# A change to a kernel

A Trainium2 kernel in Tile. Each change is traced through the code before it is run; then its result is given, and at the end why.

## The inputs

From the reference program:

~~~python
D_MODEL = 2048
BATCH = 1
SEQ = 256
DEPTH = 1
GRID_W = 64
HEAD_DIM = 128
N_HEADS = D_MODEL // HEAD_DIM
N_HEADS_NA = N_HEADS // 4
N_HEADS_DIL = N_HEADS - N_HEADS_NA
W_NA = N_HEADS_NA * HEAD_DIM
W_DIL = N_HEADS_DIL * HEAD_DIM
NA_ROWS = 8
NA_COLS = 16
NA_QCOLS = 16
NA_KCOLS = NA_QCOLS + NA_COLS
DIL_PAIRS = ((128, 1), (512, 4), (2048, 16))
D_FF = 5632
PLE_DIM = 256
ROPE_THETA = 10000.0
EPS = 1e-6
NEG = -1e30
kernel_name = "hymba_style_na_dilated_macaron_encoder"
_drawn_inputs = setup_inputs
def setup_inputs(seed: int = 0) -> dict:
    key = jax.random.key(seed)
    ks = jax.random.split(key, 24)
    D = D_MODEL
    f32 = jnp.float32
    def nrm(k, shape, scale):
        return jax.random.normal(k, shape, f32) * scale
    def gain(k):
        return 1.0 + 0.05 * jax.random.normal(k, (DEPTH, D), f32)
    return {
        "x": nrm(ks[0], (BATCH, SEQ, D), 1.0),
        "p": nrm(ks[1], (DEPTH, BATCH, SEQ, PLE_DIM), 1.0),
        "ffn1_pre_g": gain(ks[2]),
        "ffn1_w_gate": nrm(ks[3], (DEPTH, D, D_FF), D ** -0.5),
        "ffn1_w_up": nrm(ks[4], (DEPTH, D, D_FF), D ** -0.5),
        "ffn1_w_down": nrm(ks[5], (DEPTH, D_FF, D), D_FF ** -0.5),
        "ffn1_post_g": gain(ks[6]),
        "mix_pre_g": gain(ks[7]),
        "w_qkv": nrm(ks[8], (DEPTH, D, 3 * D), D ** -0.5),
        "na_rpb": nrm(ks[9], (DEPTH, N_HEADS_NA, 2 * NA_ROWS - 1, 2 * NA_COLS - 1), 0.1),
        "out_g": gain(ks[10]),
        "w_o": nrm(ks[11], (DEPTH, D, D), D ** -0.5),
        "mix_post_g": gain(ks[12]),
        "ffn2_pre_g": gain(ks[13]),
        "ffn2_w_gate": nrm(ks[14], (DEPTH, D, D_FF), D ** -0.5),
        "ffn2_w_up": nrm(ks[15], (DEPTH, D, D_FF), D ** -0.5),
        "ffn2_w_down": nrm(ks[16], (DEPTH, D_FF, D), D_FF ** -0.5),
        "ffn2_post_g": gain(ks[17]),
        "ple_pre_g": gain(ks[18]),
        "w_ple_gate": nrm(ks[19], (DEPTH, D, D), D ** -0.5),
        "w_ple_proj": nrm(ks[20], (DEPTH, PLE_DIM, D), PLE_DIM ** -0.5),
        "ple_post_g": gain(ks[21]),
    }
def setup_inputs(seed=0):
    import zlib
    import numpy as np
    out = dict(_drawn_inputs(seed))
    spreads = {}
    factors = {'ffn2_pre_g': 2.84, 'ffn2_post_g': 4.12, 'ple_pre_g': 18.896, 'ple_post_g': 3.03}
    for name, (base, spread) in spreads.items():
        noise = np.random.default_rng([zlib.crc32(name.encode()), seed]).standard_normal(out[name].shape)
        drawn = base * np.exp(spread * noise) if base else spread * noise
        out[name] = __import__('jax').numpy.asarray(drawn.astype(out[name].dtype))
    for name, factor in factors.items():
        out[name] = (out[name] * factor).astype(out[name].dtype)
    return out
~~~

## The kernel

This version passes the check below.

~~~python
from contextlib import ExitStack
import concourse.bass as bass
import concourse.tile as tile
from concourse import mybir
from concourse.masks import make_identity
from concourse._compat import with_exitstack
F32 = mybir.dt.float32
F32R = mybir.dt.float32r
AF = mybir.ActivationFunctionType
ALU = mybir.AluOpType
AX = mybir.AxisListType
PSUM = bass.MemoryType.PSUM
P = 128
D = 2048
S = 256
NT = S // P
DFF = 5632
PLE = 256
HD = 128
GW = 64
NB = 512
KB = NB // P
EPS = 1e-6
FF_GROUPS = (4, 4, 3)
SUPER = 8
MID = 3
BIG = 3.0e38
@with_exitstack
def encoder_layer(ctx: ExitStack, tc: tile.TileContext, a: dict, out: bass.AP):
    nc = tc.nc
    const = ctx.enter_context(tc.tile_pool(name="const", bufs=1))
    resid = ctx.enter_context(tc.tile_pool(name="resid", bufs=1))
    acts = ctx.enter_context(tc.tile_pool(name="acts", bufs=1))
    wpool = ctx.enter_context(tc.tile_pool(name="wpool", bufs=3))
    gpool = ctx.enter_context(tc.tile_pool(name="gpool", bufs=3))
    work = ctx.enter_context(tc.tile_pool(name="work", bufs=2))
    small = ctx.enter_context(tc.tile_pool(name="small", bufs=4))
    ps_acc = ctx.enter_context(tc.tile_pool(name="ps_acc", bufs=4, space=PSUM))
    ps_tr = ctx.enter_context(tc.tile_pool(name="ps_tr", bufs=2, space=PSUM))
    ps_o = ctx.enter_context(tc.tile_pool(name="ps_o", bufs=2, space=PSUM))
    ident = const.tile([P, P], F32, name="ident")
    make_identity(nc, ident)
    mhalf = const.tile([P, 16], F32, name="mhalf")
    nc.gpsimd.memset(mhalf, -0.5)
    def load_pairs(w, r0, nk, c0, g):
        pairs = []
        for k0 in range(0, nk, 4):
            n = min(4, nk - k0)
            raw = wpool.tile([P, 4, NB], F32, name="raw", bufs=3)
            rows_ = w[r0 + k0 * P : r0 + (k0 + n) * P, c0 : c0 + NB]
            raw_loads.append(nc.sync.dma_start(raw[:, :n], rows_.rearrange("(k p) n -> p k n", p=P)))
            for j in range(0, n, 2):
                wh = wpool.tile([P, 2, NB], F32R, name="wh", bufs=7)
                wl = wpool.tile([P, 2, NB], F32R, name="wl", bufs=7)
                if g is None:
                    nc.scalar.copy(wh, raw[:, j : j + 2])
                    nc.vector.tensor_tensor(wl, raw[:, j : j + 2], wh.bitcast(F32), op=ALU.subtract)
                else:
                    for i in range(min(2, n - j)):
                        k = r0 // P + k0 + j + i
                        nc.scalar.activation(wh[:, i], raw[:, j + i], AF.Copy, scale=g[:, k : k + 1])
                        nc.vector.scalar_tensor_tensor(
                            wl[:, i], raw[:, j + i], g[:, k : k + 1], wh[:, i].bitcast(F32),
                            op0=ALU.mult, op1=ALU.subtract,
                        )
                pairs.append((wh, wl))
        return pairs
    later, raw_loads = [], []
    def product(
        acc, lhs, w, r0, c0, g=None, first=True, last=True, steps=None, ahead=None, mid=None, jobs=True
    ):
        nk = len(lhs)
        s0 = 0
        for n in steps or [nk % SUPER] * (nk % SUPER > 0) + [SUPER] * (nk // SUPER):
            if ahead is not None:
                ahead(s0)
            pairs = load_pairs(w, r0 + s0 * P, n, c0, g)
            for t in range(NT):
                tok = slice(t * P, (t + 1) * P)
                for k in range(n):
                    if mid is not None and t == NT - 1 and s0 + n == nk and k == n - MID:
                        mid()
                    wh, wl = pairs[k // 2]
                    xh, xl = lhs[s0 + k]
                    lead = first and s0 + k == 0
                    tail = last and s0 + k == nk - 1
                    nc.tensor.matmul(acc[t], xh[:, tok], wh[:, k % 2], start=lead, stop=False)
                    nc.tensor.matmul(acc[t], xl[:, tok], wh[:, k % 2], start=False, stop=False)
                    nc.tensor.matmul(acc[t], xh[:, tok], wl[:, k % 2], start=False, stop=tail)
            s0 += n
            if jobs:
                for job in later:
                    job()
                later.clear()
    def accs(name):
        return [ps_acc.tile([P, NB], F32, name=f"{name}{t}", tag="acc") for t in range(NT)]
    def gain(g, c0, name):
        t = gpool.tile([P, NB], F32, name=name, tag="gain")
        nc.sync.dma_start(t, bass.AP(tensor=g.tensor, offset=g.offset + c0, ap=[[0, P], [1, NB]]))
        return t
    def rsqrt_mean(v, n, scale):
        m = small.tile([P, 1], F32, name="m")
        r = small.tile([P, 1], F32, name="r", bufs=30)
        c = scale * scale
        nc.vector.tensor_reduce(m, v, axis=AX.X, op=ALU.add)
        nc.gpsimd.tensor_scalar(m, m, c / n, c * EPS, op0=ALU.mult, op1=ALU.add)
        nc.gpsimd.tensor_tensor(r, m, mhalf[:, :1], op=ALU.pow)
        return r
    def squares(x, acc_col):
        sq = work.tile([P, NB], F32, name="sq", tag="sq")
        nc.scalar.activation(sq, x, AF.Square, accum_out=acc_col)
    def transposed_split(x, hi, lo, t):
        tr = ps_tr.tile([P, KB, P], F32, name="tr", tag="tr")
        for k in range(KB):
            nc.tensor.transpose(tr[:, k], x[:, k * P : (k + 1) * P], ident)
        tok = slice(t * P, (t + 1) * P)
        nc.scalar.copy(hi[:, :, tok], tr)
        nc.vector.tensor_tensor(lo[:, :, tok], tr, hi[:, :, tok].bitcast(F32), op=ALU.subtract)
    def new_split(pool, name, bufs):
        hi = pool.tile([P, KB, S], F32R, name=f"{name}_h", tag=f"{name}_h", bufs=bufs)
        lo = pool.tile([P, KB, S], F32R, name=f"{name}_l", tag=f"{name}_l", bufs=bufs)
        return hi, lo
    def rows(blocks):
        return [(hi[:, k], lo[:, k]) for hi, lo in blocks for k in range(KB)]
    h = resid.tile([P, NT, D], F32, name="h")
    row_g = const.tile([P, 5, D // P], F32, name="row_g")
    nc.sync.dma_start(row_g, a["row_gT"].rearrange("p (i k) -> p i k", i=5))
    xT = a["xT"].rearrange("(k p) s -> p k s", p=P)
    x_blocks = [new_split(acts, "u", D // NB) for _ in range(D // NB)]
    def load_x(k):
        if k % 2:
            return
        hi, lo = (u[:, k % KB : k % KB + 2] for u in x_blocks[k // KB])
        xb = work.tile([P, 2, S], F32, name="xb", tag="hg")
        nc.sync.dma_start(xb, xT[:, k : k + 2])
        nc.scalar.copy(hi, xb)
        nc.vector.tensor_tensor(lo, xb, hi.bitcast(F32), op=ALU.subtract)
    def load_h(k):
        t = k // KB - NT
        if t < 0:
            return
        with tc.issue_after(raw_loads[-1].ins):
            nc.sync.dma_start(h[:, t], a["x"][t * P : (t + 1) * P])
    def prenorm_factor(t):
        ss = small.tile([P, D // NB], F32, name="ssh")
        for b in range(D // NB):
            squares(h[:, t, b * NB : (b + 1) * NB], ss[:, b : b + 1])
        return rsqrt_mean(ss, D, 1.0)
    def residual(fg, ssf, scale, blocks, rs):
        blocks += [new_split(acts, "u", D // NB) for _ in range(D // NB)]
        r = []
        for b0 in range(0, D // NB, 2):
            for t in range(NT):
                if b0 == 0:
                    r.append(rsqrt_mean(ssf[t], D, scale))
                for b in range(b0, b0 + 2):
                    cols = slice(b * NB, (b + 1) * NB)
                    nc.vector.scalar_tensor_tensor(
                        h[:, t, cols], fg[:, t, cols], r[t], h[:, t, cols], op0=ALU.mult, op1=ALU.add
                    )
                    transposed_split(h[:, t, cols], *blocks[b], t)
                yield
        later.append(lambda: rs.extend(prenorm_factor(t) for t in range(NT)))
    def square_sums():
        return [small.tile([P, D // NB], F32, name="ssf") for _ in range(NT)]
    def swiglu(pool, f, ssf, res, blocks, rs, g_pre, w_gate, w_up, w_down, g_post):
        lhs = rows(blocks)
        f0 = 0
        for gi, ng in enumerate(FF_GROUPS):
            hid = []
            for nb in range(f0, f0 + ng):
                gate, up = accs("gate"), accs("up")
                gs = []
                def gate_out():
                    for t in range(NT):
                        s = pool.tile([P, NB], F32, name="sig")
                        nc.scalar.activation(s, gate[t], AF.Sigmoid, scale=rs[t])
                        y = pool.tile([P, NB], F32, name="gs", bufs=3)
                        nc.vector.scalar_tensor_tensor(
                            y, gate[t], rs[t], s, op0=ALU.mult, op1=ALU.mult
                        )
                        gs.append(y)
                if rs is None:
                    steps = [1, 1] + [2] * 7
                    product(gate, lhs, w_gate, 0, nb * NB, g=g_pre, steps=steps, ahead=load_x)
                    product(up, lhs, w_up, 0, nb * NB, g=g_pre, steps=[4] * 4, ahead=load_h)
                    rs = [prenorm_factor(t) for t in range(NT)]
                    gate_out()
                else:
                    product(gate, lhs, w_gate, 0, nb * NB, g=g_pre)
                    gate_out()
                    product(up, lhs, w_up, 0, nb * NB, g=g_pre)
                split = new_split(pool, "hid", 4)
                for t in range(NT):
                    y = pool.tile([P, NB], F32, name="hm")
                    nc.vector.scalar_tensor_tensor(y, up[t], rs[t], gs[t], op0=ALU.mult, op1=ALU.mult)
                    later.append(lambda y=y, split=split, t=t: transposed_split(y, *split, t))
                hid.append(split)
            last = gi == len(FF_GROUPS) - 1
            hrows = rows(hid)
            for b in range(D // NB):
                gp = gain(g_post, b * NB, "g_post") if last else None
                acc = accs("down")
                def down_out(t):
                    f_t = f[:, t, b * NB : (b + 1) * NB]
                    if gi == 0:
                        nc.scalar.copy(f_t, acc[t])
                    else:
                        nc.vector.tensor_tensor(f_t, f_t, acc[t], op=ALU.add)
                    if last:
                        squares(f_t, ssf[t][:, b : b + 1])
                        nc.vector.tensor_tensor(f_t, f_t, gp, op=ALU.mult)
                def mid():
                    down_out(0)
                    if last and b == D // NB - 1:
                        next(res)
                product(acc, hrows, w_down, f0 * NB, b * NB, mid=mid)
                down_out(1)
            f0 += ng
    with tc.tile_pool(name="ffn1", bufs=2) as pool:
        f = pool.tile([P, NT, D], F32, name="f", bufs=1)
        ssf, u_blocks, u_rs = square_sums(), [], []
        res = residual(f, ssf, 2.0, u_blocks, u_rs)
        swiglu(
            pool, f, ssf, res, x_blocks, None, row_g[:, 0],
            a["ffn1_w_gate"], a["ffn1_w_up"], a["ffn1_w_down"], a["ffn1_post_g"],
        )
        list(res)
    rs = u_rs
    mix = ctx.enter_context(ExitStack())
    pool = mix.enter_context(tc.tile_pool(name="mix", bufs=1))
    with ExitStack() as att:
        mconst = att.enter_context(tc.tile_pool(name="mconst", bufs=1))
        attn = att.enter_context(tc.tile_pool(name="attn", bufs=1))
        dil_bias = mconst.tile([P, NT, S], F32, name="dil_bias")
        nc.sync.dma_start(dil_bias, a["dil_bias"].rearrange("(t p) k -> p t k", p=P))
        na_mask = attn.tile([P, NT, S], F32, name="na_mask", tag="y", bufs=2)
        nc.sync.dma_start(na_mask, a["na_mask"].rearrange("(t p) k -> p t k", p=P))
        na_bias = [
            pool.tile([P, KB, S], F32, name="na_bias", tag=f"hid_{x}", bufs=4) for x in "hl"
        ]
        for t in range(NT):
            nc.sync.dma_start(na_bias[t], a["na_bias"][t * P : (t + 1) * P].rearrange("p (h k) -> p h k", h=KB))
            mask = na_mask[:, t].unsqueeze(1).broadcast_to([P, KB, S])
            nc.vector.tensor_tensor(na_bias[t], na_bias[t], mask, op=ALU.add)
        rope = mconst.tile([P, NT, 2, HD], F32, name="rope")
        nc.sync.dma_start(rope, a["rope"].rearrange("(t p) c d -> p t c d", p=P))
        lhs = rows(u_blocks)
        rq = []
        def query_factor():
            for t in range(NT):
                r = small.tile([P, 1], F32, name="rq", bufs=2)
                nc.vector.tensor_scalar(r, rs[t], HD**-0.5, 0.0, op0=ALU.mult, op1=ALU.add)
                rq.append(r)
        later.append(query_factor)
        def heads_transposed(acc, fac, rotate, name):
            hi, lo = (attn.tile([P, KB, S], F32R, name=f"{name}_{x}") for x in "hl")
            def turn(y, t):
                tr = ps_tr.tile([P, KB, P], F32, name="tr", tag="tr")
                for k in range(KB):
                    nc.tensor.transpose(tr[:, k], y[:, k].rearrange("p a d -> p (a d)"), ident)
                tok = slice(t * P, (t + 1) * P)
                nc.scalar.copy(hi[:, :, tok], tr)
                nc.vector.tensor_tensor(lo[:, :, tok], tr, hi[:, :, tok].bitcast(F32), op=ALU.subtract)
            for t in range(NT):
                y = attn.tile([P, KB, 2, HD // 2], F32, name="y", tag="y", bufs=2)
                src = acc[t].rearrange("p (h a d) -> p h a d", a=2, d=HD // 2)
                if rotate:
                    z = work.tile([P, KB, 2, HD // 2], F32, name="z", tag="sq")
                    cos = rope[:, t, 0].unsqueeze(1).broadcast_to([P, KB, HD])
                    nsin = rope[:, t, 1, : HD // 2].unsqueeze(1).broadcast_to([P, KB, HD // 2])
                    sin = rope[:, t, 1, HD // 2 :].unsqueeze(1).broadcast_to([P, KB, HD // 2])
                    nc.vector.scalar_tensor_tensor(
                        y.rearrange("p h a d -> p h (a d)"), acc[t].rearrange("p (h d) -> p h d", d=HD),
                        fac[t], cos, op0=ALU.mult, op1=ALU.mult,
                    )
                    nc.vector.scalar_tensor_tensor(
                        z[:, :, 0], src[:, :, 1], fac[t], nsin, op0=ALU.mult, op1=ALU.mult
                    )
                    nc.vector.scalar_tensor_tensor(
                        z[:, :, 1], src[:, :, 0], fac[t], sin, op0=ALU.mult, op1=ALU.mult
                    )
                    nc.vector.tensor_tensor(y, y, z, op=ALU.add)
                else:
                    nc.scalar.activation(y, src, AF.Copy, scale=fac[t])
                later.append(lambda y=y, t=t: turn(y, t))
            return hi, lo
        def attend(qT, kT, v, bias, o_split):
            for t in range(NT):
                tok = slice(t * P, (t + 1) * P)
                o = ps_o.tile([P, KB, HD], F32, name="o")
                den = small.tile([P, KB], F32, name="den")
                for h0 in range(0, KB, 2):
                    sc = ps_tr.tile([P, 2, S], F32, name="sc", tag="tr")
                    pr = attn.tile([P, 2, S], F32, name="pr", bufs=2)
                    for j in range(2):
                        hh = h0 + j
                        for i, (x, y) in enumerate(((0, 0), (1, 0), (0, 1))):
                            nc.tensor.matmul(
                                sc[:, j], qT[x][:, hh, tok], kT[y][:, hh], start=i == 0, stop=i == 2
                            )
                    for j in range(2):
                        hh = h0 + j
                        sb = attn.tile([P, S], F32, name="sb", bufs=2)
                        nmax = small.tile([P, 1], F32, name="nmax")
                        nc.vector.tensor_tensor_reduce(
                            sb, sc[:, j], bias(t, hh), -1.0, BIG,
                            op0=ALU.add, op1=ALU.min, accum_out=nmax,
                        )
                        nc.scalar.activation(
                            pr[:, j], sb, AF.Exp, bias=nmax, scale=-1.0, accum_out=den[:, hh : hh + 1]
                        )
                    pt = ps_tr.tile([P, 2, NT, P], F32, name="pt", tag="tr")
                    for j in range(2):
                        for kt in range(NT):
                            nc.tensor.transpose(pt[:, j, kt], pr[:, j, kt * P : (kt + 1) * P], ident)
                    pts = attn.tile([P, 2, NT, P], F32, name="pts", bufs=2)
                    nc.scalar.copy(pts, pt)
                    for j in range(2):
                        hh = h0 + j
                        for kt in range(NT):
                            nc.tensor.matmul(
                                o[:, hh], pts[:, j, kt], v[:, kt, hh * HD : (hh + 1) * HD],
                                start=kt == 0, stop=kt == NT - 1,
                            )
                sq = work.tile([P, KB, HD], F32, name="sq", tag="sq")
                nc.scalar.activation(sq, o, AF.Square)
                ss = small.tile([P, KB], F32, name="sso")
                nc.vector.tensor_reduce(ss, sq, axis=AX.X, op=ALU.add)
                d2 = small.tile([P, KB], F32, name="d2")
                nc.vector.scalar_tensor_tensor(d2, den, HD * EPS, den, op0=ALU.mult, op1=ALU.mult)
                nc.vector.tensor_tensor(ss, ss, d2, op=ALU.add)
                nc.vector.tensor_scalar(ss, ss, 1.0 / HD, 0.0, op0=ALU.mult, op1=ALU.add)
                ro = small.tile([P, KB], F32, name="ro")
                nc.gpsimd.tensor_tensor(ro, ss, mhalf[:, :KB], op=ALU.pow)
                on = work.tile([P, KB, HD], F32, name="on", tag="hg")
                nc.vector.tensor_tensor(
                    on, o, ro.unsqueeze(2).broadcast_to([P, KB, HD]), op=ALU.mult
                )
                on = on.rearrange("p h d -> p (h d)")
                later.append(lambda on=on, t=t: transposed_split(on, *o_split, t))
        w_na, w_dil = 4 * HD, 12 * HD
        o_blocks = []
        for g in range(4):
            if g == 0:
                c = (0, w_na, 2 * w_na)
            else:
                c = tuple(3 * w_na + i * w_dil + (g - 1) * NB for i in range(3))
            acc = accs("q")
            product(acc, lhs, a["w_qkv"], 0, c[0], g=row_g[:, 1])
            qT = heads_transposed(acc, rq, g > 0, "qT")
            acc = accs("k")
            product(acc, lhs, a["w_qkv"], 0, c[1], g=row_g[:, 1])
            kT = heads_transposed(acc, rs, g > 0, "kT")
            acc = accs("v")
            product(acc, lhs, a["w_qkv"], 0, c[2], g=row_g[:, 1])
            v = attn.tile([P, NT, NB], F32, name="v")
            for t in range(NT):
                nc.scalar.activation(v[:, t], acc[t], AF.Copy, scale=rs[t])
            o_split = new_split(pool, "hid", 4)
            if g == 0:
                bias = lambda t, hh: na_bias[t][:, hh]
            else:
                bias = lambda t, hh: dil_bias[:, t]
            attend(qT, kT, v, bias, o_split)
            o_blocks.append(o_split)
    lhs = rows(o_blocks)
    pool2 = mix.enter_context(tc.tile_pool(name="mix_f", bufs=1))
    f = pool2.tile([P, NT, D], F32, name="f")
    ssf, u_blocks, rs = square_sums(), [], []
    res = residual(f, ssf, 1.0, u_blocks, rs)
    early = 12
    def mix_out(b, acc, t, gp):
        squares(acc[t], ssf[t][:, b : b + 1])
        nc.vector.tensor_tensor(f[:, t, b * NB : (b + 1) * NB], acc[t], gp, op=ALU.mult)
    started = []
    for b in range(2):
        acc = accs("mo")
        product(acc, lhs[:early], a["w_o"], 0, b * NB, g=row_g[:, 4], last=False, jobs=b > 0)
        started.append(acc)
    for b in range(D // NB):
        gp = gain(a["mix_post_g"], b * NB, "g_post")
        acc = started[b] if b < 2 else accs("mo")
        def mid():
            mix_out(b, acc, 0, gp)
            if b == D // NB - 1:
                next(res)
        k0 = early if b < 2 else 0
        product(acc, lhs[k0:], a["w_o"], k0 * P, b * NB, g=row_g[:, 4], first=k0 == 0, mid=mid)
        mix_out(b, acc, 1, gp)
    list(res)
    mix.close()
    ffn2 = ctx.enter_context(ExitStack())
    f_pool = ffn2.enter_context(tc.tile_pool(name="f2", bufs=1, side="right"))
    p_h = work.tile([P, PLE // P, S], F32R, name="p_h", tag="hg")
    p_l = work.tile([P, PLE // P, S], F32R, name="p_l", tag="hg")
    with tc.tile_pool(name="ffn2", bufs=2) as pool:
        pT = pool.tile([P, PLE // P, S], F32, name="pT", tag="hm")
        nc.sync.dma_start(pT, a["pT"].rearrange("(k p) s -> p k s", p=P))
        nc.scalar.copy(p_h, pT)
        nc.vector.tensor_tensor(p_l, pT, p_h.bitcast(F32), op=ALU.subtract)
        f = f_pool.tile([P, NT, D], F32, name="f")
        ssf, ple_blocks, ple_rs = square_sums(), [], []
        res = residual(f, ssf, 2.0, ple_blocks, ple_rs)
        swiglu(
            pool, f, ssf, res, u_blocks, rs, row_g[:, 2],
            a["ffn2_w_gate"], a["ffn2_w_up"], a["ffn2_w_down"], a["ffn2_post_g"],
        )
    pool = ctx.enter_context(tc.tile_pool(name="ple", bufs=1))
    p_rows = [(p_h[:, k], p_l[:, k]) for k in range(PLE // P)]
    pp = []
    for b in range(D // NB):
        acc = accs("pp")
        product(acc, p_rows, a["w_ple_proj"], 0, b * NB)
        for t in range(NT):
            y = pool.tile([P, NB], F32, name="pp", bufs=NT * D // NB)
            nc.scalar.copy(y, acc[t])
            pp.append(y)
    list(res)
    ffn2.close()
    rs = ple_rs
    lhs = rows(ple_blocks)
    z = pool.tile([P, NT, D], F32, name="z")
    ssz = square_sums()
    for b in range(D // NB):
        cols = slice(b * NB, (b + 1) * NB)
        gp = gain(a["ple_post_g"], b * NB, "g_post")
        acc = accs("pg")
        product(acc, lhs, a["w_ple_gate"], 0, b * NB, g=row_g[:, 3])
        for t in range(NT):
            s = pool.tile([P, NB], F32, name="sig", bufs=2)
            nc.scalar.activation(s, acc[t], AF.Sigmoid, scale=rs[t])
            nc.vector.tensor_tensor(s, s, pp[b * NT + t], op=ALU.mult)
            squares(s, ssz[t][:, b : b + 1])
            nc.vector.tensor_tensor(z[:, t, cols], s, gp, op=ALU.mult)
    for t in range(NT):
        r = rsqrt_mean(ssz[t], D, 1.0)
        for b in range(D // NB):
            cols = slice(b * NB, (b + 1) * NB)
            nc.vector.scalar_tensor_tensor(
                z[:, t, cols], z[:, t, cols], r, h[:, t, cols], op0=ALU.mult, op1=ALU.add
            )
            nc.sync.dma_start(out[t * P : (t + 1) * P, cols], z[:, t, cols])
def _shape_constants():
    import numpy as np
    inv = np.float32(10000.0) ** (-np.arange(0, HD, 2, dtype=np.float32) / np.float32(HD))
    ang = np.arange(S, dtype=np.float32)[:, None] * inv.astype(np.float32)[None, :]
    cos, sin = np.cos(ang).astype(np.float32), np.sin(ang).astype(np.float32)
    rope = np.stack([cos, cos, -sin, sin], axis=1).reshape(S, 2, HD)
    i, j = np.arange(S)[:, None], np.arange(S)[None, :]
    count = np.zeros((S, S), np.int64)
    for window, dil in ((128, 1), (512, 4), (2048, 16)):
        reach = window // (2 * dil)
        count += ((i - j) % dil == 0) & (np.abs(i // dil - j // dil) <= reach)
    dil_bias = np.where(count > 0, np.log(np.maximum(count, 1)), -1e30).astype(np.float32)
    qc, kc = np.arange(S)[:, None] % GW, np.arange(S)[None, :] % GW
    q0 = np.clip(qc - 8, 0, GW - 16)
    na_mask = np.where((kc >= q0) & (kc < q0 + 16), 0.0, -1e30).astype(np.float32)
    return {"rope": rope, "dil_bias": dil_bias, "na_mask": na_mask}
def _bias_rows(rpb):
    import numpy as np
    i, j = np.arange(S)[:, None], np.arange(S)[None, :]
    dr = j // GW - i // GW + 7
    dc = np.clip(j % GW - i % GW + 15, 0, 30)
    return rpb[:, dr, dc].transpose(1, 0, 2).reshape(S, -1)
_WEIGHTS = [
    "ffn1_w_gate", "ffn1_w_up", "ffn1_w_down", "w_qkv", "w_o",
    "ffn2_w_gate", "ffn2_w_up", "ffn2_w_down", "w_ple_gate", "w_ple_proj",
]
_ROW_GAINS = ["ffn1_pre_g", "mix_pre_g", "ffn2_pre_g", "ple_pre_g", "out_g"]
_GAINS = ["ffn1_post_g", "mix_post_g", "ffn2_post_g", "ple_post_g"]
def kernel(**inputs):
    import numpy as np
    import concourse.bacc as bacc
    from concourse.bass_utils import run_bass_kernel_spmd
    x = np.asarray(inputs["x"])[0]
    arrays = {
        "x": x,
        "xT": x.T,
        "pT": np.asarray(inputs["p"])[0, 0].T,
        "row_gT": np.concatenate(
            [np.asarray(inputs[n])[0].reshape(D // P, P).T for n in _ROW_GAINS], axis=1
        ),
        "na_bias": _bias_rows(np.asarray(inputs["na_rpb"])[0]),
    }
    for name in _WEIGHTS + _GAINS:
        arrays[name] = np.asarray(inputs[name])[0]
    arrays.update(_shape_constants())
    arrays = {k: np.ascontiguousarray(v) for k, v in arrays.items()}
    nc = bacc.Bacc("TRN2", target_bir_lowering=False, num_devices=1, dynamic_dma_scratch_size=2048)
    aps = {
        k: nc.dram_tensor(f"in_{k}", v.shape, mybir.dt.from_np(v.dtype), kind="ExternalInput").ap()
        for k, v in arrays.items()
    }
    out = nc.dram_tensor("out", (S, D), F32, kind="ExternalOutput").ap()
    with tile.TileContext(nc) as tc:
        encoder_layer(tc, aps, out)
    r = run_bass_kernel_spmd(nc, [{f"in_{k}": v for k, v in arrays.items()}], core_ids=[0])
    return r.results[0]["out"].reshape(1, S, D)
~~~

## The check

Each version is built for the chip and then run in the instruction-level simulator with its race detector on. The run must end, and the outputs must be finite and agree with the reference within bounds. A version can fail by a data race, a semaphore race, a deadlock, NaN or inf, wrong values, a read of memory that it has not written, or a refusal by the build. The simulator fills memory that was never written with NaN and refuses most reads of bytes that still belong to an earlier tile. Tile gives a tile its slot at its first write; tiles of one tag take their slots in the order in which the code first writes them, while other ready work may be reordered; a deadlock over slots is found when the kernel is built.

## Change 1, to the kernel above

~~~diff
--- before.py
+++ after.py
@@ -21,7 +21,7 @@
 NB = 512
 KB = NB // P
 EPS = 1e-6
-FF_GROUPS = (4, 4, 3)
+FF_GROUPS = (3, 3, 3, 2)
 SUPER = 8
 MID = 3
 BIG = 3.0e38
@@ -32,66 +32,128 @@
     resid = ctx.enter_context(tc.tile_pool(name="resid", bufs=1))
     acts = ctx.enter_context(tc.tile_pool(name="acts", bufs=1))
     wpool = ctx.enter_context(tc.tile_pool(name="wpool", bufs=3))
-    gpool = ctx.enter_context(tc.tile_pool(name="gpool", bufs=3))
+    gpool = ctx.enter_context(tc.tile_pool(name="gpool", bufs=1))
     work = ctx.enter_context(tc.tile_pool(name="work", bufs=2))
     small = ctx.enter_context(tc.tile_pool(name="small", bufs=4))
-    ps_acc = ctx.enter_context(tc.tile_pool(name="ps_acc", bufs=4, space=PSUM))
+    ps_acc = ctx.enter_context(tc.tile_pool(name="ps_acc", bufs=6, space=PSUM))
     ps_tr = ctx.enter_context(tc.tile_pool(name="ps_tr", bufs=2, space=PSUM))
-    ps_o = ctx.enter_context(tc.tile_pool(name="ps_o", bufs=2, space=PSUM))
     ident = const.tile([P, P], F32, name="ident")
     make_identity(nc, ident)
     mhalf = const.tile([P, 16], F32, name="mhalf")
     nc.gpsimd.memset(mhalf, -0.5)
-    def load_pairs(w, r0, nk, c0, g):
-        pairs = []
+    def load_rows(w, r0, n, c0, pool=wpool, bufs=3):
+        raw = pool.tile([P, 4, NB], F32, name="raw", bufs=bufs)
+        rows_ = w[r0 : r0 + n * P, c0 : c0 + NB]
+        raw_loads.append(nc.sync.dma_start(raw[:, :n], rows_.rearrange("(k p) n -> p k n", p=P)))
+        return raw
+    def split(raw):
+        n = raw.shape[1]
+        wh = wpool.tile([P, 2, NB], F32R, name="wh", bufs=6)
+        wl = wpool.tile([P, 2, NB], F32R, name="wl", bufs=6)
+        nc.scalar.copy(wh[:, :n], raw)
+        nc.vector.tensor_tensor(wl[:, :n], raw, wh[:, :n].bitcast(F32), op=ALU.subtract)
+        return [(wh[:, i], wl[:, i]) for i in range(n)]
+    def load_parts(w, r0, nk, c0):
+        parts = []
         for k0 in range(0, nk, 4):
             n = min(4, nk - k0)
-            raw = wpool.tile([P, 4, NB], F32, name="raw", bufs=3)
-            rows_ = w[r0 + k0 * P : r0 + (k0 + n) * P, c0 : c0 + NB]
-            raw_loads.append(nc.sync.dma_start(raw[:, :n], rows_.rearrange("(k p) n -> p k n", p=P)))
+            raw = load_rows(w, r0 + k0 * P, n, c0)
             for j in range(0, n, 2):
-                wh = wpool.tile([P, 2, NB], F32R, name="wh", bufs=7)
-                wl = wpool.tile([P, 2, NB], F32R, name="wl", bufs=7)
-                if g is None:
-                    nc.scalar.copy(wh, raw[:, j : j + 2])
-                    nc.vector.tensor_tensor(wl, raw[:, j : j + 2], wh.bitcast(F32), op=ALU.subtract)
-                else:
-                    for i in range(min(2, n - j)):
-                        k = r0 // P + k0 + j + i
-                        nc.scalar.activation(wh[:, i], raw[:, j + i], AF.Copy, scale=g[:, k : k + 1])
-                        nc.vector.scalar_tensor_tensor(
-                            wl[:, i], raw[:, j + i], g[:, k : k + 1], wh[:, i].bitcast(F32),
-                            op0=ALU.mult, op1=ALU.subtract,
-                        )
-                pairs.append((wh, wl))
-        return pairs
-    later, raw_loads = [], []
+                parts += split(raw[:, j : min(j + 2, n)])
+        return parts
+    def mac(acc, xs, parts, first=False, last=False):
+        for i, ((xh, xl), (wh, wl)) in enumerate(zip(xs, parts)):
+            lead, tail = first and i == 0, last and i == len(parts) - 1
+            nc.tensor.matmul(acc, xh, wh, start=lead, stop=False)
+            nc.tensor.matmul(acc, xl, wh, start=False, stop=False)
+            nc.tensor.matmul(acc, xh, wl, start=False, stop=tail)
+    def of_tile(lhs, t):
+        tok = slice(t * P, (t + 1) * P)
+        return [(hi[:, tok], lo[:, tok]) for hi, lo in lhs]
+    later, raw_loads, ffn_pool = [], [], [None]
     def product(
-        acc, lhs, w, r0, c0, g=None, first=True, last=True, steps=None, ahead=None, mid=None, jobs=True
+        acc, lhs, w, r0, c0, first=True, last=True, steps=None, ahead=None, mid=None, jobs=True
     ):
         nk = len(lhs)
         s0 = 0
         for n in steps or [nk % SUPER] * (nk % SUPER > 0) + [SUPER] * (nk // SUPER):
             if ahead is not None:
                 ahead(s0)
-            pairs = load_pairs(w, r0 + s0 * P, n, c0, g)
+            parts = load_parts(w, r0 + s0 * P, n, c0)
             for t in range(NT):
-                tok = slice(t * P, (t + 1) * P)
-                for k in range(n):
-                    if mid is not None and t == NT - 1 and s0 + n == nk and k == n - MID:
-                        mid()
-                    wh, wl = pairs[k // 2]
-                    xh, xl = lhs[s0 + k]
-                    lead = first and s0 + k == 0
-                    tail = last and s0 + k == nk - 1
-                    nc.tensor.matmul(acc[t], xh[:, tok], wh[:, k % 2], start=lead, stop=False)
-                    nc.tensor.matmul(acc[t], xl[:, tok], wh[:, k % 2], start=False, stop=False)
-                    nc.tensor.matmul(acc[t], xh[:, tok], wl[:, k % 2], start=False, stop=tail)
+                xs = of_tile(lhs[s0 : s0 + n], t)
+                lead, tail = first and s0 == 0, last and s0 + n == nk
+                cut = n - MID if mid is not None and t == NT - 1 and s0 + n == nk else 0
+                if cut > 0:
+                    mac(acc[t], xs[:cut], parts[:cut], first=lead)
+                    lead = False
+                if mid is not None and t == NT - 1 and s0 + n == nk:
+                    mid()
+                cut = max(cut, 0)
+                mac(acc[t], xs[cut:], parts[cut:], first=lead, last=tail)
             s0 += n
             if jobs:
-                for job in later:
-                    job()
-                later.clear()
+                run_later()
+    def run_later():
+        for job in later:
+            job()
+        later.clear()
+    def pair_product(lhs, sums, wa, ca, wb, cb):
+        a11, a12 = of_tile(lhs[:2], 0), of_tile(lhs[2:4], 0)
+        a22 = of_tile(lhs[2:4], 1)
+        s1, s2, s3, s4 = sums
+        nk = len(lhs)
+        def bank(x):
+            return ps_acc.tile([P, NB], F32, name=f"pair_{x}", tag="acc")
+        def part(name):
+            return ffn_pool[0].tile([P, NB], F32, name=name, tag="part", bufs=6)
+        def add(out_, x, y):
+            nc.vector.tensor_tensor(out_, x, y, op=ALU.add)
+        def rest(w, k, c, accs_, first=False, last=False):
+            parts = load_parts(w, k * P, 4, c)
+            for t, acc in accs_:
+                mac(acc, of_tile(lhs[k : k + 4], t), parts, first=first, last=last)
+        ra = load_rows(wa, 0, 4, ca, pool=ffn_pool[0], bufs=2)
+        rb = load_rows(wb, 0, 4, cb, pool=ffn_pool[0], bufs=2)
+        x = bank("x")
+        mac(x, a11, split(ra[:, :2]), first=True, last=True)
+        p1 = part("p1")
+        nc.scalar.copy(p1, x)
+        add(ra[:, :2], ra[:, :2], rb[:, :2])
+        x = bank("x")
+        mac(x, s1, split(ra[:, :2]), first=True, last=True)
+        r5 = part("r5")
+        nc.scalar.copy(r5, x)
+        v, z = bank("v"), bank("z")
+        rest(wb, 4, cb, [(1, v), (0, z)], first=True)
+        run_later()
+        add(ra[:, :2], ra[:, :2], rb[:, 2:])
+        x = bank("x")
+        mac(x, s2, split(ra[:, :2]), first=True, last=True)
+        w_ = part("w")
+        add(w_, x, p1)
+        mac(z, s4, split(rb[:, 2:]))
+        add(rb[:, 2:], rb[:, :2], rb[:, 2:])
+        rest(wb, 8, cb, [(1, v), (0, z)])
+        x = bank("x")
+        mac(x, s3, split(rb[:, 2:]), first=True, last=True)
+        v_ = part("v")
+        add(v_, x, w_)
+        nc.vector.tensor_tensor(w_, r5, w_, op=ALU.subtract)
+        nc.vector.tensor_tensor(r5, r5, v_, op=ALU.subtract)
+        y, x = bank("y"), bank("x")
+        mac(y, a12, split(ra[:, 2:]), first=True)
+        add(ra[:, :2], ra[:, :2], ra[:, 2:])
+        rest(wb, 12, cb, [(1, v), (0, z)], last=True)
+        add(r5, v, r5)
+        add(w_, z, w_)
+        mac(x, a22, split(ra[:, :2]), first=True)
+        for k in (4, 8, 12):
+            rest(wa, k, ca, [(0, y), (1, x)], last=k == 12)
+        assert nk == 16
+        add(p1, y, p1)
+        add(v_, x, v_)
+        return (p1, v_), (w_, r5)
     def accs(name):
         return [ps_acc.tile([P, NB], F32, name=f"{name}{t}", tag="acc") for t in range(NT)]
     def gain(g, c0, name):
@@ -109,13 +171,33 @@
     def squares(x, acc_col):
         sq = work.tile([P, NB], F32, name="sq", tag="sq")
         nc.scalar.activation(sq, x, AF.Square, accum_out=acc_col)
-    def transposed_split(x, hi, lo, t):
+    def transposed_split(x, hi, lo, t, g=None, tag="sq"):
         tr = ps_tr.tile([P, KB, P], F32, name="tr", tag="tr")
         for k in range(KB):
             nc.tensor.transpose(tr[:, k], x[:, k * P : (k + 1) * P], ident)
         tok = slice(t * P, (t + 1) * P)
+        if g is not None:
+            y = work.tile([P, KB, P], F32, name="y_g", tag=tag)
+            nc.vector.tensor_tensor(y, tr, g.unsqueeze(2).broadcast_to([P, KB, P]), op=ALU.mult)
+            tr = y
         nc.scalar.copy(hi[:, :, tok], tr)
         nc.vector.tensor_tensor(lo[:, :, tok], tr, hi[:, :, tok].bitcast(F32), op=ALU.subtract)
+        return tr
+    def token_sums(a11, a12, a21, a22):
+        hi, lo = (
+            acts.tile([P, 2, 2, 2, P], F32R, name=f"sums_{x}", tag=f"sums_{x}") for x in "hl"
+        )
+        y = [work.tile([P, 2, 2, P], F32, name="y_s", tag="sq") for _ in range(2)]
+        nc.vector.tensor_tensor(y[0][:, 0], a21, a22, op=ALU.subtract)
+        nc.vector.tensor_tensor(y[0][:, 1], y[0][:, 0], a11, op=ALU.subtract)
+        nc.vector.tensor_tensor(y[1][:, 0], a11, a21, op=ALU.subtract)
+        nc.vector.tensor_tensor(y[1][:, 1], a12, y[0][:, 1], op=ALU.add)
+        for i in range(2):
+            nc.scalar.copy(hi[:, i], y[i])
+            nc.vector.tensor_tensor(lo[:, i], y[i], hi[:, i].bitcast(F32), op=ALU.subtract)
+        return [
+            [(hi[:, i, j, k], lo[:, i, j, k]) for k in range(2)] for i in range(2) for j in range(2)
+        ]
     def new_split(pool, name, bufs):
         hi = pool.tile([P, KB, S], F32R, name=f"{name}_h", tag=f"{name}_h", bufs=bufs)
         lo = pool.tile([P, KB, S], F32R, name=f"{name}_l", tag=f"{name}_l", bufs=bufs)
@@ -127,14 +209,20 @@
     nc.sync.dma_start(row_g, a["row_gT"].rearrange("p (i k) -> p i k", i=5))
     xT = a["xT"].rearrange("(k p) s -> p k s", p=P)
     x_blocks = [new_split(acts, "u", D // NB) for _ in range(D // NB)]
+    x_first = []
     def load_x(k):
         if k % 2:
             return
         hi, lo = (u[:, k % KB : k % KB + 2] for u in x_blocks[k // KB])
         xb = work.tile([P, 2, S], F32, name="xb", tag="hg")
         nc.sync.dma_start(xb, xT[:, k : k + 2])
-        nc.scalar.copy(hi, xb)
-        nc.vector.tensor_tensor(lo, xb, hi.bitcast(F32), op=ALU.subtract)
+        xg = work.tile([P, 2, S], F32, name="xg", tag="y0" if k < KB else "sq")
+        g = row_g[:, 0, k : k + 2]
+        nc.vector.tensor_tensor(xg, xb, g.unsqueeze(2).broadcast_to([P, 2, S]), op=ALU.mult)
+        nc.scalar.copy(hi, xg)
+        nc.vector.tensor_tensor(lo, xg, hi.bitcast(F32), op=ALU.subtract)
+        if k < KB:
+            x_first.append(xg)
     def load_h(k):
         t = k // KB - NT
         if t < 0:
@@ -146,9 +234,9 @@
         for b in range(D // NB):
             squares(h[:, t, b * NB : (b + 1) * NB], ss[:, b : b + 1])
         return rsqrt_mean(ss, D, 1.0)
-    def residual(fg, ssf, scale, blocks, rs):
+    def residual(fg, ssf, scale, blocks, rs, g, sums=None):
         blocks += [new_split(acts, "u", D // NB) for _ in range(D // NB)]
-        r = []
+        r, y0 = [], []
         for b0 in range(0, D // NB, 2):
             for t in range(NT):
                 if b0 == 0:
@@ -158,44 +246,56 @@
                     nc.vector.scalar_tensor_tensor(
                         h[:, t, cols], fg[:, t, cols], r[t], h[:, t, cols], op0=ALU.mult, op1=ALU.add
                     )
-                    transposed_split(h[:, t, cols], *blocks[b], t)
+                    y = transposed_split(
+                        h[:, t, cols], *blocks[b], t, g[:, b * KB : (b + 1) * KB],
+                        tag="y0" if b == 0 else "sq",
+                    )
+                    if b == 0:
+                        y0.append(y)
                 yield
+        if sums is not None:
+            later.append(lambda: sums.extend(token_sums(*(y[:, i : i + 2] for y in y0 for i in (0, 2)))))
         later.append(lambda: rs.extend(prenorm_factor(t) for t in range(NT)))
     def square_sums():
         return [small.tile([P, D // NB], F32, name="ssf") for _ in range(NT)]
-    def swiglu(pool, f, ssf, res, blocks, rs, g_pre, w_gate, w_up, w_down, g_post):
+    def swiglu(pool, f, ssf, res, blocks, rs, sums, w_gate, w_up, w_down, g_post):
         lhs = rows(blocks)
+        ffn_pool[0] = pool
         f0 = 0
+        def gated(x, t):
+            s = pool.tile([P, NB], F32, name="sig", bufs=1)
+            nc.scalar.activation(s, x, AF.Sigmoid, scale=rs[t])
+            y = pool.tile([P, NB], F32, name="gs", bufs=3)
+            nc.vector.scalar_tensor_tensor(y, x, rs[t], s, op0=ALU.mult, op1=ALU.mult)
+            return y
         for gi, ng in enumerate(FF_GROUPS):
             hid = []
             for nb in range(f0, f0 + ng):
-                gate, up = accs("gate"), accs("up")
-                gs = []
-                def gate_out():
-                    for t in range(NT):
-                        s = pool.tile([P, NB], F32, name="sig")
-                        nc.scalar.activation(s, gate[t], AF.Sigmoid, scale=rs[t])
-                        y = pool.tile([P, NB], F32, name="gs", bufs=3)
-                        nc.vector.scalar_tensor_tensor(
-                            y, gate[t], rs[t], s, op0=ALU.mult, op1=ALU.mult
-                        )
-                        gs.append(y)
-                if rs is None:
-                    steps = [1, 1] + [2] * 7
-                    product(gate, lhs, w_gate, 0, nb * NB, g=g_pre, steps=steps, ahead=load_x)
-                    product(up, lhs, w_up, 0, nb * NB, g=g_pre, steps=[4] * 4, ahead=load_h)
-                    rs = [prenorm_factor(t) for t in range(NT)]
-                    gate_out()
+                c0 = nb * NB
+                if nb > 0:
+                    gate, up = pair_product(lhs, sums, w_gate, c0, w_up, c0)
+                    gs = [gated(gate[t], t) for t in range(NT)]
                 else:
-                    product(gate, lhs, w_gate, 0, nb * NB, g=g_pre)
-                    gate_out()
-                    product(up, lhs, w_up, 0, nb * NB, g=g_pre)
-                split = new_split(pool, "hid", 4)
+                    gate, up = accs("gate"), accs("up")
+                    if rs is None:
+                        steps = [1, 1] + [2] * 7
+                        product(gate, lhs, w_gate, 0, c0, steps=steps, ahead=load_x)
+                        a1, a2 = x_first
+                        half = [slice(t * P, (t + 1) * P) for t in range(NT)]
+                        sums += token_sums(*(x[:, :, h_] for h_ in half for x in (a1, a2)))
+                        product(up, lhs, w_up, 0, c0, steps=[4] * 4, ahead=load_h)
+                        rs = [prenorm_factor(t) for t in range(NT)]
+                        gs = [gated(gate[t], t) for t in range(NT)]
+                    else:
+                        product(gate, lhs, w_gate, 0, c0)
+                        gs = [gated(gate[t], t) for t in range(NT)]
+                        product(up, lhs, w_up, 0, c0)
+                split_ = new_split(pool, "hid", 3)
                 for t in range(NT):
-                    y = pool.tile([P, NB], F32, name="hm")
+                    y = up[t] if nb > 0 else pool.tile([P, NB], F32, name="hm", tag="part", bufs=6)
                     nc.vector.scalar_tensor_tensor(y, up[t], rs[t], gs[t], op0=ALU.mult, op1=ALU.mult)
-                    later.append(lambda y=y, split=split, t=t: transposed_split(y, *split, t))
-                hid.append(split)
+                    later.append(lambda y=y, s_=split_, t=t: transposed_split(y, *s_, t))
+                hid.append(split_)
             last = gi == len(FF_GROUPS) - 1
             hrows = rows(hid)
             for b in range(D // NB):
@@ -214,15 +314,15 @@
                     down_out(0)
                     if last and b == D // NB - 1:
                         next(res)
-                product(acc, hrows, w_down, f0 * NB, b * NB, mid=mid)
+                product(acc, hrows, w_down, f0 * NB, b * NB, steps=[KB] * ng, mid=mid)
                 down_out(1)
             f0 += ng
     with tc.tile_pool(name="ffn1", bufs=2) as pool:
         f = pool.tile([P, NT, D], F32, name="f", bufs=1)
         ssf, u_blocks, u_rs = square_sums(), [], []
-        res = residual(f, ssf, 2.0, u_blocks, u_rs)
+        res = residual(f, ssf, 2.0, u_blocks, u_rs, row_g[:, 1])
         swiglu(
-            pool, f, ssf, res, x_blocks, None, row_g[:, 0],
+            pool, f, ssf, res, x_blocks, None, [],
             a["ffn1_w_gate"], a["ffn1_w_up"], a["ffn1_w_down"], a["ffn1_post_g"],
         )
         list(res)
@@ -285,10 +385,10 @@
                     nc.scalar.activation(y, src, AF.Copy, scale=fac[t])
                 later.append(lambda y=y, t=t: turn(y, t))
             return hi, lo
-        def attend(qT, kT, v, bias, o_split):
+        def attend(qT, kT, v, bias, o_split, g):
             for t in range(NT):
                 tok = slice(t * P, (t + 1) * P)
-                o = ps_o.tile([P, KB, HD], F32, name="o")
+                o = ps_acc.tile([P, KB, HD], F32, name="o", tag="acc")
                 den = small.tile([P, KB], F32, name="den")
                 for h0 in range(0, KB, 2):
                     sc = ps_tr.tile([P, 2, S], F32, name="sc", tag="tr")
@@ -338,7 +438,7 @@
                     on, o, ro.unsqueeze(2).broadcast_to([P, KB, HD]), op=ALU.mult
                 )
                 on = on.rearrange("p h d -> p (h d)")
-                later.append(lambda on=on, t=t: transposed_split(on, *o_split, t))
+                later.append(lambda on=on, t=t: transposed_split(on, *o_split, t, g))
         w_na, w_dil = 4 * HD, 12 * HD
         o_blocks = []
         for g in range(4):
@@ -347,13 +447,13 @@
             else:
                 c = tuple(3 * w_na + i * w_dil + (g - 1) * NB for i in range(3))
             acc = accs("q")
-            product(acc, lhs, a["w_qkv"], 0, c[0], g=row_g[:, 1])
+            product(acc, lhs, a["w_qkv"], 0, c[0])
             qT = heads_transposed(acc, rq, g > 0, "qT")
             acc = accs("k")
-            product(acc, lhs, a["w_qkv"], 0, c[1], g=row_g[:, 1])
+            product(acc, lhs, a["w_qkv"], 0, c[1])
             kT = heads_transposed(acc, rs, g > 0, "kT")
             acc = accs("v")
-            product(acc, lhs, a["w_qkv"], 0, c[2], g=row_g[:, 1])
+            product(acc, lhs, a["w_qkv"], 0, c[2])
             v = attn.tile([P, NT, NB], F32, name="v")
             for t in range(NT):
                 nc.scalar.activation(v[:, t], acc[t], AF.Copy, scale=rs[t])
@@ -362,13 +462,13 @@
                 bias = lambda t, hh: na_bias[t][:, hh]
             else:
                 bias = lambda t, hh: dil_bias[:, t]
-            attend(qT, kT, v, bias, o_split)
+            attend(qT, kT, v, bias, o_split, row_g[:, 4, g * KB : (g + 1) * KB])
             o_blocks.append(o_split)
     lhs = rows(o_blocks)
     pool2 = mix.enter_context(tc.tile_pool(name="mix_f", bufs=1))
     f = pool2.tile([P, NT, D], F32, name="f")
-    ssf, u_blocks, rs = square_sums(), [], []
-    res = residual(f, ssf, 1.0, u_blocks, rs)
+    ssf, u_blocks, u_sums, rs = square_sums(), [], [], []
+    res = residual(f, ssf, 1.0, u_blocks, rs, row_g[:, 2], u_sums)
     early = 12
     def mix_out(b, acc, t, gp):
         squares(acc[t], ssf[t][:, b : b + 1])
@@ -376,7 +476,7 @@
     started = []
     for b in range(2):
         acc = accs("mo")
-        product(acc, lhs[:early], a["w_o"], 0, b * NB, g=row_g[:, 4], last=False, jobs=b > 0)
+        product(acc, lhs[:early], a["w_o"], 0, b * NB, last=False, jobs=b > 0)
         started.append(acc)
     for b in range(D // NB):
         gp = gain(a["mix_post_g"], b * NB, "g_post")
@@ -386,7 +486,7 @@
             if b == D // NB - 1:
                 next(res)
         k0 = early if b < 2 else 0
-        product(acc, lhs[k0:], a["w_o"], k0 * P, b * NB, g=row_g[:, 4], first=k0 == 0, mid=mid)
+        product(acc, lhs[k0:], a["w_o"], k0 * P, b * NB, first=k0 == 0, mid=mid)
         mix_out(b, acc, 1, gp)
     list(res)
     mix.close()
@@ -395,15 +495,15 @@
     p_h = work.tile([P, PLE // P, S], F32R, name="p_h", tag="hg")
     p_l = work.tile([P, PLE // P, S], F32R, name="p_l", tag="hg")
     with tc.tile_pool(name="ffn2", bufs=2) as pool:
-        pT = pool.tile([P, PLE // P, S], F32, name="pT", tag="hm")
+        pT = pool.tile([P, PLE // P, S], F32, name="pT", tag="part", bufs=6)
         nc.sync.dma_start(pT, a["pT"].rearrange("(k p) s -> p k s", p=P))
         nc.scalar.copy(p_h, pT)
         nc.vector.tensor_tensor(p_l, pT, p_h.bitcast(F32), op=ALU.subtract)
         f = f_pool.tile([P, NT, D], F32, name="f")
         ssf, ple_blocks, ple_rs = square_sums(), [], []
-        res = residual(f, ssf, 2.0, ple_blocks, ple_rs)
+        res = residual(f, ssf, 2.0, ple_blocks, ple_rs, row_g[:, 3])
         swiglu(
-            pool, f, ssf, res, u_blocks, rs, row_g[:, 2],
+            pool, f, ssf, res, u_blocks, rs, u_sums,
             a["ffn2_w_gate"], a["ffn2_w_up"], a["ffn2_w_down"], a["ffn2_post_g"],
         )
     pool = ctx.enter_context(tc.tile_pool(name="ple", bufs=1))
@@ -426,7 +526,7 @@
         cols = slice(b * NB, (b + 1) * NB)
         gp = gain(a["ple_post_g"], b * NB, "g_post")
         acc = accs("pg")
-        product(acc, lhs, a["w_ple_gate"], 0, b * NB, g=row_g[:, 3])
+        product(acc, lhs, a["w_ple_gate"], 0, b * NB)
         for t in range(NT):
             s = pool.tile([P, NB], F32, name="sig", bufs=2)
             nc.scalar.activation(s, acc[t], AF.Sigmoid, scale=rs[t])
@@ -487,7 +587,7 @@
         arrays[name] = np.asarray(inputs[name])[0]
     arrays.update(_shape_constants())
     arrays = {k: np.ascontiguousarray(v) for k, v in arrays.items()}
-    nc = bacc.Bacc("TRN2", target_bir_lowering=False, num_devices=1, dynamic_dma_scratch_size=2048)
+    nc = bacc.Bacc("TRN2", target_bir_lowering=False, num_devices=1, dynamic_dma_scratch_size=512)
     aps = {
         k: nc.dram_tensor(f"in_{k}", v.shape, mybir.dt.from_np(v.dtype), kind="ExternalInput").ap()
         for k, v in arrays.items()
~~~

### Trace

1. Hunks in order.
- `FF_GROUPS` becomes (3,3,3,2), sum 11.
- `gpool` goes to 1 buffer, `ps_acc` to 6, and `ps_o` goes.
- `load_pairs` becomes `load_rows`/`split`/`load_parts`/`mac`, with `wh`/`wl` at 6 slots and no gain.
- `product` is rewritten over parts.
- `pair_product` is new: ffn-pool tags "raw" (2) and "part" (6), banks of "acc".
- `transposed_split` gets `g`; `token_sums` is new (`sums_h`, `sums_l`).
- `load_x` applies the gain (tags "y0", "sq").
- `residual` gets `g` and `sums`; `swiglu` is rebuilt, `hid` at 3.
- `attend` puts `o` in "acc" and passes a gain.
- Callers drop `g=`; DMA scratch goes to 512.

2. Are the PSUM banks enough? `ps_acc` has one tag of 6 banks and `ps_tr` has one tag of 2, so 8 in all. `o` is [P,4,128] fp32 = 2048 bytes, one bank.

3. SBUF in bytes per partition, FFN phase.
- const: 512+64+320 = 896. `h`: 16384.
- acts: 8×4096 + 2×4096 = 40960.
- wpool: 3×8192 + 12×4096 = 73728. gpool: 2048.
- work: "sq", "hg", "y0", each 2×2048 = 12288.
- small: 64 tiles of 32 = 2048. Subtotal 148352.
- ffn: `f` 16384, raw 16384, part 12288, sig 2048, gs 6144, hid 24576 = 77824.

Total 226176, plus 512 scratch = 226688, against 224 KiB = 229376, so 2688 spare. The mix phase adds 32768+38912 = 71680, giving 220032. The SBUF page gives 224 KiB active, and the 16 KiB carveout is what the scratch argument sets here: the old mix phase already held 220032, above 208 KiB. The sum fits, though narrowly; any further reserve by the builder is not printed.

4. Is the gain applied exactly once? It moves from weight rows to activations. `row_g[:, i, k]` is indexed by channel block k. `residual` slices `g[:, b*KB:(b+1)*KB]` for block b, and `load_x` takes `row_g[:, 0, k:k+2]`. Indices per consumer: qkv 1, ffn2 2, ple 3, `w_o` 4 sliced by head group. `h` is untouched, so `prenorm_factor` still sums raw squares. In `attend`, the lambda captures parameter `g`, a slice fixed per call. Hidden blocks and `p_rows` pass no gain, as their products had none.

5. Does `product` keep start and stop right? With nk=16 and steps 8,8: the last step at t=1 has cut=5; the first `mac` call has lead False, then `mid()`, then three parts with last=True. With nk=4 (`w_o` tail), cut=1. The down product has steps 4,4,4 (4,4 for ng=2) and cut=1 only on the last. With n=1 (first gate steps), `split` fills `wh[:, :1]` and returns one part, so the unwritten half is never read. At most four `wh` are live in an 8-step, against 6 slots.

6. The algebra of `pair_product`. A is tokens × k halves; B11=`ra[:, :2]`, B21=`ra[:, 2:]`, B12=`rb[:, :2]`, B22=`rb[:, 2:]`. `token_sums` gives s1=A21−A22, s2=s1−A11, s3=A11−A21, s4=A12+s2.
- p1=A11·B11; r5=s1(B11+B12); w=p1+s2(B11+B12+B22); v_=w+s3(B12+B22).
- C11=p1+A12·B21: the code's `add(p1, y, p1)`.
- C12 should be r5−w+s4·B22. Coefficients: r5−w = −A11B11+s1B11+s1B12−s2B11−s2B12−s2B22. With s1−s2=A11 this is A11B12−s2B22; adding s4B22 leaves A11B12+A12B22. Correct.
- C22=r5−v_ = A11B12−s2B22−s3B12−s3B22. A11−s3=A21 and −(s2+s3)=A22, so A21B12+A22B22. Correct.
- C21=v_+A22(B11+B12+B22+B21): v_ = A11B11+s2(B11+B12+B22)+s3(B12+B22); the B11 coefficient is A11+s2+A22=A21, B12 is s2+s3+A22=0, B22 likewise 0, B21 is A22. Correct.

7. Are the in-place weights read before being overwritten? `split(rb[:, 2:])` for s4 precedes `add(rb[:, 2:], …)`; `ra[:, :2]` takes B12, then B22 from the still raw `rb[:, 2:]`, then B21. Each order holds, and Tile orders the overlapping accesses.

8. Remaining k rows: `rest` at 4, 8, 12 serves both tokens. v and z start at 4 with first=True and stop at 12; s4 joins z without start. y starts with a12 and x with a22, both stopping at k==12. Each group has its own bank, so a start clears no neighbour. Return order (p1, v_) is gate tokens 0 and 1, (w_, r5) is up 0 and 1.

9. Do the sums arrive in the right halves? For ffn1 `x_first` gets xg at k=0 and 2, and the call yields a11,a12,a21,a22. In `residual` the comprehension gives t0 k01, t0 k23, t1 k01, t1 k23, the same. Both "y0" tiles live until `token_sums` and there are two slots. In ffn2 the closure in `later` runs inside the first gate product (nb=0), before nb=1 reads `sums`; `rs` is filled in the same run, before `gated`.

10. "part" slots: after a pair, p1, v_ (gate) and w_, r5 (up) exist. `gated` ends the first two. The next pair writes p1 and r5 into the remaining two of six; `run_later()` then reads the old up tiles before `w_` is written. The nb=0 `hm` and `pT` use the same 2048-byte size. Never above six live.

11. Other slots in code order. "acc": v, z, y, x plus a finished x at most; four `started` banks plus two for `mo`. "sq": `token_sums` holds two, and nothing else of that tag is written until it ends. "sig" at 1: each is consumed before the next t. "gain" at 1: both `down_out` calls (or both `mix_out`) read `gp` before the next `gain`. `hid` at 3: last-block transposes run after the down product's first step, before step ng−1 reads them; for ng=2 hid[0] ran in the second pair and hid[1] is read at step 1. New groups write `hid` after the down reads.

12. Operands: `transposed_split` with `g` has one PSUM input plus SBUF; `add(w_, x, p1)` likewise. F32R matmul operands are all written as F32R by copy or subtract. GpSimd gets no PSUM. No DMA is issued from GpSimd, so the small scratch serves none of these transfers.

13. Weighing: algebra, flags and slot lifetimes all close. The riskiest new access is the read of the up tiles in "part" by the deferred transposes, closed by `run_later()` standing before `w_ = part("w")` with six slots. What stays open is the 2688-byte SBUF margin; rounding of the sums should stay far inside tolerance with hi/lo products. The forecast is a pass, with a build refusal for space as the next likeliest.

Verdict before the run: it passes the check (chance of passing: 84 in 100).

### Result

The version passed the check. It also gave the right result on a Trainium2 chip.

## Why change 1 passed

A near version deadlocked:

~~~text
DeadlockException: Deadlock detected!
Tile g_post_13641 (needed by I-13642, InstDMACopy from kernel.py::155) is waiting for a slot of tag 'gain' of pool 'gpool' (bufs=1); all of that tag's slots are held by g_post_13547.
Tile y_s_8779 (needed by I-8781, InstTensorTensor from kernel.py::185) is waiting for a slot of tag 'hg' of pool 'work' (bufs=2); all of that tag's slots are held by p_h_8693, p_l_8694.
Tile raw_9240 (needed by I-9241, InstDMACopy from kernel.py::47) is waiting for a slot of tag 'raw' (without tag= or offset=, a tile's tag is its name) of pool 'wpool' (bufs=4); all of that tag's slots are held by raw_9035, raw_9037, raw_9139, raw_9196.
[cut]
~~~

From that version to this one (the hunks that bear on the fault; 3 others are left out):

~~~diff
--- before.py
+++ after.py
@@ -42,6 +42,6 @@
     mhalf = const.tile([P, 16], F32, name="mhalf")
     nc.gpsimd.memset(mhalf, -0.5)
-    def load_rows(w, r0, n, c0):
-        raw = wpool.tile([P, 4, NB], F32, name="raw", bufs=4)
+    def load_rows(w, r0, n, c0, pool=wpool, bufs=3):
+        raw = pool.tile([P, 4, NB], F32, name="raw", bufs=bufs)
         rows_ = w[r0 : r0 + n * P, c0 : c0 + NB]
         raw_loads.append(nc.sync.dma_start(raw[:, :n], rows_.rearrange("(k p) n -> p k n", p=P)))
@@ -107,12 +107,13 @@
             return ps_acc.tile([P, NB], F32, name=f"pair_{x}", tag="acc")
         def part(name):
-            return ffn_pool[0].tile([P, NB], F32, name=name, tag="part", bufs=5)
+            return ffn_pool[0].tile([P, NB], F32, name=name, tag="part", bufs=6)
         def add(out_, x, y):
             nc.vector.tensor_tensor(out_, x, y, op=ALU.add)
-        def rest(w, k, c, accs_, first=None, last=False):
+        def rest(w, k, c, accs_, first=False, last=False):
             parts = load_parts(w, k * P, 4, c)
             for t, acc in accs_:
-                mac(acc, of_tile(lhs[k : k + 4], t), parts, first=first is acc, last=last)
-        ra, rb = load_rows(wa, 0, 4, ca), load_rows(wb, 0, 4, cb)
+                mac(acc, of_tile(lhs[k : k + 4], t), parts, first=first, last=last)
+        ra = load_rows(wa, 0, 4, ca, pool=ffn_pool[0], bufs=2)
+        rb = load_rows(wb, 0, 4, cb, pool=ffn_pool[0], bufs=2)
         x = bank("x")
         mac(x, a11, split(ra[:, :2]), first=True, last=True)
@@ -120,33 +121,38 @@
         nc.scalar.copy(p1, x)
         add(ra[:, :2], ra[:, :2], rb[:, :2])
-        z = bank("z")
-        mac(z, s1, split(ra[:, :2]), first=True, last=True)
+        x = bank("x")
+        mac(x, s1, split(ra[:, :2]), first=True, last=True)
         r5 = part("r5")
-        nc.scalar.copy(r5, z)
-        v = bank("v")
-        rest(wb, 4, cb, [(1, v), (0, z)], first=v)
+        nc.scalar.copy(r5, x)
+        v, z = bank("v"), bank("z")
+        rest(wb, 4, cb, [(1, v), (0, z)], first=True)
         run_later()
         add(ra[:, :2], ra[:, :2], rb[:, 2:])
-        mac(x, s2, split(ra[:, :2]), last=True)
+        x = bank("x")
+        mac(x, s2, split(ra[:, :2]), first=True, last=True)
         w_ = part("w")
-        nc.scalar.copy(w_, x)
+        add(w_, x, p1)
         mac(z, s4, split(rb[:, 2:]))
         add(rb[:, 2:], rb[:, :2], rb[:, 2:])
         rest(wb, 8, cb, [(1, v), (0, z)])
-        mac(x, s3, split(rb[:, 2:]), last=True)
-        nc.vector.tensor_tensor(r5, r5, x, op=ALU.subtract)
-        y = bank("y")
+        x = bank("x")
+        mac(x, s3, split(rb[:, 2:]), first=True, last=True)
+        v_ = part("v")
+        add(v_, x, w_)
+        nc.vector.tensor_tensor(w_, r5, w_, op=ALU.subtract)
+        nc.vector.tensor_tensor(r5, r5, v_, op=ALU.subtract)
+        y, x = bank("y"), bank("x")
         mac(y, a12, split(ra[:, 2:]), first=True)
         add(ra[:, :2], ra[:, :2], ra[:, 2:])
-        rest(wa, 4, ca, [(0, y), (1, x)])
-        mac(x, a22, split(ra[:, :2]))
         rest(wb, 12, cb, [(1, v), (0, z)], last=True)
-        nc.vector.tensor_tensor(r5, r5, v, op=ALU.add)
-        nc.vector.tensor_tensor(w_, z, w_, op=ALU.subtract)
-        rest(wa, 8, ca, [(0, y), (1, x)])
-        rest(wa, 12, ca, [(0, y), (1, x)], last=True)
+        add(r5, v, r5)
+        add(w_, z, w_)
+        mac(x, a22, split(ra[:, :2]), first=True)
+        for k in (4, 8, 12):
+            rest(wa, k, ca, [(0, y), (1, x)], last=k == 12)
         assert nk == 16
-        nc.vector.tensor_tensor(p1, y, p1, op=ALU.add)
-        return (p1, x), (w_, r5)
+        add(p1, y, p1)
+        add(v_, x, v_)
+        return (p1, v_), (w_, r5)
     def accs(name):
         return [ps_acc.tile([P, NB], F32, name=f"{name}{t}", tag="acc") for t in range(NT)]
@@ -166,5 +172,5 @@
         sq = work.tile([P, NB], F32, name="sq", tag="sq")
         nc.scalar.activation(sq, x, AF.Square, accum_out=acc_col)
-    def transposed_split(x, hi, lo, t, g=None, tag="hg"):
+    def transposed_split(x, hi, lo, t, g=None, tag="sq"):
         tr = ps_tr.tile([P, KB, P], F32, name="tr", tag="tr")
         for k in range(KB):
@@ -182,5 +188,5 @@
             acts.tile([P, 2, 2, 2, P], F32R, name=f"sums_{x}", tag=f"sums_{x}") for x in "hl"
         )
-        y = [work.tile([P, 2, 2, P], F32, name="y_s", tag="hg") for _ in range(2)]
+        y = [work.tile([P, 2, 2, P], F32, name="y_s", tag="sq") for _ in range(2)]
         nc.vector.tensor_tensor(y[0][:, 0], a21, a22, op=ALU.subtract)
         nc.vector.tensor_tensor(y[0][:, 1], y[0][:, 0], a11, op=ALU.subtract)
@@ -309,5 +315,5 @@
                     if last and b == D // NB - 1:
                         next(res)
-                product(acc, hrows, w_down, f0 * NB, b * NB, mid=mid)
+                product(acc, hrows, w_down, f0 * NB, b * NB, steps=[KB] * ng, mid=mid)
                 down_out(1)
             f0 += ng
~~~

The likeliest place to break was the work pool's two "hg" slots during ffn2. `p_h` and `p_l` take both before `swiglu` and are last read by the `w_ple_proj` products after it. Any "hg" tile first written between those points waits for reads that code order puts later.

The near version did that: `token_sums` had `name="y_s", tag="hg"`. The job left by the mix `residual` runs inside ffn2's first gate product, after `p_h` and `p_l` are written. Its message names this pair: `y_s_8779` waits for 'hg', held by `p_h_8693, p_l_8694`. The entries for `raw_9240` and `g_post_13641` are likely consequences, since `pair_product` keeps its weights until the sums exist; the message does not link them.

Here `y_s` uses "sq", whose other users finish promptly, and `transposed_split` defaults to `tag="sq"`. `residual` likewise passes `"y0" if b == 0 else "sq"`. That matters because `next(res)` runs in the last down product, before the products that read `p_h`. Apart from `p_h` and `p_l`, what remains in "hg" (`xb`, `on`) is written and last read before that span. The rule comes from the message: a first write needs a free slot of its tag.

The trace in hindsight. The forecast was right, but the trace closed slots by tag without asking what holds "hg" through ffn2. Step 11 came nearest, finding `token_sums` safe in "sq"; it never names `p_h` or `p_l`, and step 13 picked "part" as the riskiest access.

Step 10 is false in "the remaining two of six": with the gate tiles ended only the two up tiles are live, so four are free, and the peak is four live. Its conclusion of never above six stands.

Recounted, the FFN total of 226688 leaves 2688 bytes, and the old mix phase is 220032, as step 3 says. The algebra in step 6 also holds. The passing build settles the space doubt of step 13. No step rested on left-out lines.

To carry over. When a change adds or retags scratch tiles in a shared pool, list which tiles hold each tag across the phase where the new write runs, including deferred jobs and generator steps, and check that, where they hold all of that tag's slots, their last readers do not come later in code order.
